# A change to a kernel

A Trainium2 kernel in raw Bass. Each change is traced through the code before it is run; then its result is given, and at the end why.

## The inputs

From the reference program:

~~~python
D_MODEL = 1024
BATCH = 1
SEQ = 256
DEPTH = 2
DEC_BATCH = 8
DEC_SEQ = 4
PAST_LEN = 1024
PAGE_SIZE = 128
N_A_LAYERS = DEPTH // 2
N_B_LAYERS = DEPTH - N_A_LAYERS
N_DENSE = (DEPTH + 1) // 2
N_MOE = DEPTH // 2
A_HEADS = 8
A_DQK = D_MODEL // (2 * A_HEADS)
A_DV = D_MODEL // A_HEADS
A_CHUNK = 64
GATE_CAP = 15.0
A_PROJ = A_HEADS * (2 * A_DQK + 2 * A_DV + 2)
B_HEADS = 8
Q_LORA = 384
KV_LORA = 256
NOPE_DIM = 128
ROPE_DIM = 64
B_DV = 128
ROPE_THETA = 10000.0
Q_BLOCK = 128
SOFTMAX_SCALE = (NOPE_DIM + ROPE_DIM) ** -0.5
D_FF = 2752
N_EXPERTS = 8
TOP_K = 2
D_FF_EXPERT = 3584
EPS = 1e-6
kernel_name = "yoco_mlstm_mla_moe_step"
~~~

The reference program's inputs, by name, type and shape:

~~~text
x_prompt: float32 [1, 256, 1024]
x_sample: float32 [8, 4, 1024]
state_C: float32 [1, 8, 8, 64, 128]
state_n: float32 [1, 8, 8, 64]
state_m: float32 [1, 8, 8]
cache_ckv: float32 [80, 128, 256]
cache_krope: float32 [80, 128, 64]
page_table: int32 [8, 8]
g_norm_a: float32 [1, 1024]
w_in_a: float32 [1, 1024, 3088]
b_gate_a: float32 [1, 16]
g_head_a: float32 [1, 8, 128]
w_out_a: float32 [1, 1024, 1024]
g_kv: float32 [1024]
w_dkv: float32 [1024, 320]
g_ckv: float32 [256]
w_uk: float32 [256, 8, 128]
w_uv: float32 [256, 8, 128]
g_norm_b: float32 [1, 1024]
w_dq: float32 [1, 1024, 384]
g_q: float32 [1, 384]
w_uq: float32 [1, 384, 1536]
w_o_b: float32 [1, 1024, 1024]
g_ffn_d: float32 [1, 1024]
w_gate_d: float32 [1, 1024, 2752]
w_up_d: float32 [1, 1024, 2752]
w_down_d: float32 [1, 2752, 1024]
g_ffn_m: float32 [1, 1024]
w_router: float32 [1, 1024, 8]
w_gate_m: float32 [1, 8, 1024, 3584]
w_up_m: float32 [1, 8, 1024, 3584]
w_down_m: float32 [1, 8, 3584, 1024]
g_final: float32 [1024]
~~~

## The kernel

This version passes the check below. Parts that the changes do not touch are left out, as marked.

~~~python
import math
from contextlib import ExitStack
import concourse.bass as bass
from concourse import mybir
F32 = mybir.dt.float32
I32 = mybir.dt.int32
U32 = mybir.dt.uint32
F32R = mybir.dt.float32r
P = 128
D = 1024
DC = D // P
TP = 256
NB, NS = 8, 4
TS = NB * NS
T = TP + TS
# ... lines 16 to 20 left out
NOPE, ROPE = 128, 64
CKV = 256
CT = CKV // P
# ... lines 24 to 26 left out
PAGE = 128
NPG = 8
PAST = NPG * PAGE
FF = 2752
FT = (FF + P - 1) // P
FLAST = FF - (FT - 1) * P
E = 8
FE = 3584
CW = 512
CE = FE // CW
KD = CW // P
SLOTS = 7
# ... lines 39 to 52 stand in the diff
G0, GROWS = {}, 0
for _name, _rows in GAINS:
    G0[_name] = GROWS
    GROWS += _rows
CONSTS = [("ident", P), ("ones", P), ("pmask", P), ("smask", (NB // 4) * TS), ("cos", T), ("sin", T),
          ("rot", ROPE), ("bsel", NB), ("eps", 1), ("one", 1)]
# ... lines 59 to 65 stand in the diff
    C0[_name] = (CCOLS, _cols)
    CCOLS += _cols
# ... lines 68 to 74 left out
def build(nc, i, out):
# ... lines 76 to 78 left out
    with ExitStack() as ctx:
        ctx.enter_context(nc.allow_non_contiguous_dma(reason="state vectors and gate biases: a few KiB in all"))
        def sb(name, shape, dt=F32):
            return ctx.enter_context(nc.sbuf_tensor(name, shape, dt))
        def sem(name):
# ... lines 84 to 91 stand in the diff
        cs = sb("cs", [P, CCOLS])
        gT = sb("gT", [P, GROWS])
        wg = sb("wg", [P, DC, 2 * H])
        cols = sb("cols", [P, 16])
        tiny = sb("tiny", [H, 32])
        ints = sb("ints", [1, 8], I32)
        pages = sb("pages", [1, NB * NPG], I32)
        with nc.sbuf_tensor("arena", [P, ARENA], F32) as arena:
# ... lines 100 to 109 stand in the diff
        def c(name, rows=P):
            a, n = C0[name]
            return cs[0:rows, a:a + n]
        def mc(name):
            a, n = M0[name]
            return arena[:, MAT + a:MAT + a + n]
        def gain(name, k):
            return gT[:, G0[name] + k:G0[name] + k + 1]
        def area(at, *dims, rows=P):
            n = 1
            for d in dims:
                n *= d
            v = arena[0:rows, at:at + n]
            if len(dims) == 2:
                return v.rearrange("p (a b) -> p a b", a=dims[0])
            if len(dims) == 3:
                return v.rearrange("p (a b d) -> p a b d", a=dims[0], b=dims[1])
            return v
        ident, ones = c("ident"), c("ones")
# ... lines 129 to 184 left out
        acc_sq = area(0, DC, T)
        def stdv(k):
# ... lines 187 to 198 stand in the diff
        rt = area(8192, 544)
        taken = [0]
# ... lines 201 to 205 left out
        lg, mk, pos, oh1, oh2, top, idf = (table(3, E) for _ in range(7))
        gk, cnt, fl, cum, nf, posI = table(3, 2), table(E), table(2 * E), table(2 * E), table(8), table(3, ITEMS + 1)
        sel, part16 = table(EXTRA, 2 * E), table(EXTRA, 2 * E)
        kb, pos2, rB, row, rsel = table(EXTRA), table(3, 2 * E), table(E), table(3, E), table(3, E)
        rowf = table(2, 3)
        wide48 = area(6144, 3, EXTRA, 2 * E)
        idx = sb("idx", [P, 1], U32)
        outrow = sb("outrow", [P, 2, 3], U32)
        idu = sb("idu", [P, 3, 8], U32)
        names = """ld_const ld_x ld_gain ld_tiny ld_wg ld_state ld_ac ld_pages ld_wr ld_gf
# ... lines 216 to 219 left out
            ckv_raw ckv_ready kr_ready cq_raw cq_ready ss2_full std2_ready sq2_ready
            uk_ready qn_ready rr_ready qr_ready rot_full ql_ready
# ... lines 222 to 228 stand in the diff
        ck_full = [sem(f"ck_full{b}") for b in range(NB)]
        cr_full = [sem(f"cr_full{b}") for b in range(NB)]
        w_full = [sem(f"w_full{k}") for k in range(SLOTS)]
        half_full = [sem(f"half_full{k}") for k in range(HALVES)]
# ... lines 233 to 268 left out
        CH = {name: n for n, (name, _) in enumerate(chunks)}
        slot_of = [0, 1, 4, 5, 2, 3, 6] + [n % 4 for n in range(CH["uq0"] + 1 - SLOTS)] + [4, 5, 6, 0]
        arrive, slot_sum, behind = [], [0] * SLOTS, []
        for n, (_, parts) in enumerate(chunks):
# ... lines 273 to 275 left out
        release = {}
# ... lines 277 to 284 left out
        FGU = len(FHALF)
# ... lines 286 to 294 left out
        def f_consumed(h):
            if h < FGU:
                last = min(2 * (h // 2) + 2, FT)
# ... lines 298 to 300 left out
        elsewhere = {"uv": rflat[:, 18688:18688 + 2 * H * DV], "wo0": rflat[:, 20736:20736 + SLOTW],
                     "wo1": arena[:, 13248:13248 + SLOTW]}
        def home(name):
# ... lines 304 to 316 stand in the diff
            return (half_full[place(h % IH)], it * (16 * IH // HALVES) + 16 * (h // HALVES + 1))
        NU = 2 * H
        def filler(u):
            return range(GB * CG * u // NU, GB * CG * (u + 1) // NU)
        def turned_by_a(n):
# ... lines 322 to 333 stand in the diff
            n_ga, n_gd = [0], [0]
            def arrived(name):
                pe.wait_ge(w_full[slot_of[CH[name]]], arrive[CH[name]])
# ... lines 337 to 358 left out
            def split_product(o, a, b, start, stop):
                pe.matmul(o, a[0], b[0], start=start, stop=False)
                pe.matmul(o, a[1], b[0], start=False, stop=False)
                return pe.matmul(o, a[0], b[1], start=False, stop=stop)
            def sum_squares(k, chunks_, sq, first):
                if k:
                    pe.wait_ge(S["std_ready"], k)
                for m in range(chunks_):
                    pe.wait_ge(S["sq_ready"], first + m + 1)
# ... lines 368 to 371 left out
            pe.transpose(bank[4][:, 0:GROWS], Dh[0][0:GROWS, 0:P], ident[0:GROWS, 0:GROWS]).then_inc(S["gt_full"], 1)
# ... lines 373 to 540 left out
            for h in range(FGU, len(FHALF)):
                pe.wait_ge(S["f_lo"], h + 1)
                w = [fview(wpart[:, h % STAGES, part, :], h) for part in range(2)]
                first = (h - FGU) % 2 == 0
# ... lines 545 to 632 left out
            def cache_group(n):
# ... lines 634 to 643 left out
                part, half = g // 2, g % 2
# ... lines 645 to 776 left out
            tri = mc("tri")
            for t0, tn, tt in TOK:
                ins = product(bank[4][:, 32 + tt * E:32 + (tt + 1) * E],
                              [(ones, mk[:, s, :]) for s in range(tt)] + [(tri, mk[:, tt, :])])
            ins = product(bank[4][:, 64:64 + E], [(ones, mk[:, s, :]) for s in range(3)])
# ... lines 782 to 862 stand in the diff
            def link(ins):
                chain[0] += 1
                ins.then_inc(S["dchain"], 1)
                v.wait_ge(S["dchain"], chain[0])
            def low(dst, src, high):
                return v.tensor_tensor(dst, src, high.bitcast(F32), ALU.subtract)
# ... lines 869 to 887 left out
            v.tensor_scalar(tiny[:, 2:4], tiny[:, 0:2], 1.0 / CAP, None, ALU.mult).then_inc(S["bg_ready"], 1)
# ... lines 889 to 904 left out
            def step(row, t):
# ... lines 906 to 925 left out
            v.tensor_scalar(rM, rM, -1.0, None, ALU.mult).then_inc(S["rows_ready"], 1)
# ... lines 927 to 962 left out
            def weights(h):
                v.wait_ge(S["exp_done"], h + 1)
                s, w = bank[2 + h % 2], Wt[h % 2]
                v.tensor_tensor(w[:, 0:TP + P], Dh[h % 2][:, 0:TP + P], s[:, 0:TP + P], ALU.mult)
                v.tensor_tensor(Ws[h % 4], Dh[h % 2][0:TS, TP + P:WM], s[0:TS, TP + P:WM],
                                ALU.mult).then_inc(S["W_made"], 1)
# ... lines 969 to 1030 left out
            def f_split(h):
                name, a0, w = FHALF[h]
                v.wait_ge(S["f_hi"], h + 1)
                dst, high = (fview(wpart[:, h % STAGES, part, :], h) for part in (1, 0))
# ... lines 1035 to 1126 left out
            def p_weights(u):
                keys = (units[u][1] + 1) * P
                p = prob2[u % 2][:, 0:keys]
                v.tensor_scalar(p, p, reciprocal_sum(u, P), None, ALU.mult).then_inc(S["p_ready"], 1)
# ... lines 1131 to 1146 left out
            def cache_evac(n):
                v.wait_ge(S["tp_full"], n + 1)
                j, part, half = n // CG % GB, n % CG // 2, n % 2
# ... lines 1150 to 1161 left out
            def s_out(g, rs):
                v.wait_ge(S["av_full"], g + 1)
                v.tensor_scalar(osb, bank[4][:, 0:CKV], rs, None, ALU.mult).then_inc(S["os_ready"], 1)
            def turned(g):
                v.wait_ge(S["ol_full"], NU + g + 1)
                v.tensor_copy(qls[:, :, g * GB:(g + 1) * GB, :].rearrange("p a b n -> p a (b n)"),
                              bank[2][:, 0:CT * P].rearrange("p (a n) -> p a n", a=CT)).then_inc(S["ol_ready"], 1)
# ... lines 1169 to 1181 left out
            s_weights(1)
            s_out(1, rs)
# ... lines 1184 to 1196 stand in the diff
                    for half in range(2):
                        o = in_d()
# ... lines 1199 to 1205 stand in the diff
                link(v.max(top[:, tt, :], lg[:, tt, :]))
                link(v.max_index(idu[:, tt, :], top[:, tt, :], lg[:, tt, :]))
# ... lines 1208 to 1212 left out
            v.tensor_tensor(mk, mk, mc("valid").unsqueeze(2).to_broadcast([P, 3, E]), ALU.mult).then_inc(S["mask_ready"], 1)
# ... lines 1214 to 1219 left out
            link(v.tensor_copy(posI[:, :, 0:E], pos))
            def one_hots(item):
                for tt in range(3):
# ... lines 1223 to 1231 stand in the diff
            slot_tokens(1)
            link(v.tensor_tensor_scan(cum, fl, mc("kbase"), 0.0, ALU.add, ALU.min))
# ... lines 1234 to 1237 left out
            link(v.tensor_tensor(sel, extras(cum), mc("jidx").rearrange("p (j x) -> p j x", j=EXTRA), ALU.is_equal))
            link(v.tensor_tensor(sel, sel, extras(fl), ALU.mult))
            link(v.tensor_tensor(part16, sel, extras(mc("eidx")), ALU.mult))
            link(v.reduce_sum(nf[:, 1:1 + EXTRA], part16, AX.X))
            v.tensor_copy(ints[0:1, 0:2 + EXTRA], nf[0:1, 0:2 + EXTRA]).then_inc(S["tables_ready"], 1)
            link(v.tensor_tensor(part16, sel, extras(mc("kbase")), ALU.mult))
            link(v.reduce_sum(kb, part16, AX.X))
            link(v.tensor_copy(pos2.rearrange("p a (e k) -> p a e k", k=2), pos.unsqueeze(3).to_broadcast([P, 3, E, 2])))
            link(v.tensor_tensor(wide48, pos2.unsqueeze(2).to_broadcast([P, 3, EXTRA, 2 * E]),
                                 sel.unsqueeze(1).to_broadcast([P, 3, EXTRA, 2 * E]), ALU.mult))
            link(v.reduce_sum(posI[:, :, E:E + EXTRA], wide48, AX.X))
            link(v.tensor_tensor(posI[:, :, E:E + EXTRA], posI[:, :, E:E + EXTRA], kb.unsqueeze(1).to_broadcast([P, 3, EXTRA]),
# ... lines 1250 to 1270 stand in the diff
            for k, oh in enumerate((oh1, oh2)):
                link(v.tensor_tensor(rsel, oh, row, ALU.mult))
# ... lines 1273 to 1299 stand in the diff
                    ins = v.scalar_tensor_tensor(out=acc[0:tn, tt, :], in0=expert_out[0:tn, k, tt, :], scalar=gk[0:tn, tt, k:k + 1],
                                                 in1=acc[0:tn, tt, :], op0=ALU.mult, op1=ALU.add)
# ... lines 1302 to 1304 left out
            for t0, tn, tt in TOK:
                v.wait_ge(S["fin_ss"], tt + 1)
                s = cols[0:tn, 8 + tt:9 + tt]
                link(v.reciprocal(s, s))
                v.scalar_tensor_tensor(out=acc[0:tn, tt, :], in0=acc[0:tn, tt, :], scalar=s, in1=gfin[0:tn, :],
                                       op0=ALU.mult, op1=ALU.mult).then_inc(S["fin_ready"], 1)
        @block.scalar
        def _(a):
# ... lines 1313 to 1318 left out
            def link(ins):
                n_link[0] += 1
                ins.then_inc(S["achain"], 1)
                a.wait_ge(S["achain"], n_link[0])
# ... lines 1323 to 1326 left out
            def high(dst, src):
                return a.activation(dst, src, ACT.Copy)
            def squares(chunks_, src, dst, sem_, first, m0=0):
                for m in range(m0, m0 + chunks_):
                    a.wait_ge(S[sem_], first + m + 1)
# ... lines 1332 to 1344 left out
            for m in range(HP):
                o = in_a()
                a.activation(qT[:, m, :], o[:, 0:T], ACT.Copy, scale=DK ** -0.5).then_inc(S["ga_free"], 1)
# ... lines 1348 to 1360 left out
            def gate_copy(m):
                a.wait_ge(S["og_full"], m + 1)
                a.activation(oT[:, m, :], bank[0][:, 0:T], ACT.Copy).then_inc(S["og_free"], 1)
# ... lines 1364 to 1417 left out
            for h in range(len(FHALF)):
# ... lines 1419 to 1427 left out
                if h % 2 and 3 <= h < FGU + 2:
                    for f in (h - 3, h - 2):
                        rows = P if f < FT - 1 else FLAST
                        a.wait_ge(S["gd_free"], GD_FFN + f + 1)
                        high(hp[0:rows, 0, f, :], sg[f % 3][0:rows, :]).then_inc(S["hp_hi"], 1)
# ... lines 1433 to 1442 left out
            for h in range(H):
# ... lines 1444 to 1447 left out
                a.activation(qn[h % 2], o[:, 0:T], ACT.Copy).then_inc(S["ga_free"], 1)
                o = in_a()
                a.activation(rtmp[h % 2], o[0:ROPE, 0:T], ACT.Copy).then_inc(S["ga_free"], 1)
# ... lines 1451 to 1458 left out
            def cache_evac(n):
                a.wait_ge(S["tp_full"], n + 1)
                j, part, half = n // CG % GB, n % CG // 2, n % 2
# ... lines 1462 to 1470 left out
            def s_weights(g):
                a.wait_ge(S["pt_full"], NU + 3 * g + 1)
                a.activation(PTs[:, 0:4 * P], bank[2][:, :], ACT.Copy).then_inc(S["pta_ready"], 1)
            def uv_evac(h):
                a.wait_ge(S["uv_full"], h + 1)
                a.activation(xn[:, h, 0:TP], bank[h % 2][:, 0:TP], ACT.Copy).then_inc(S["uv_free"], 1)
# ... lines 1477 to 1491 left out
            s_exp(1)
            for h in range(2, H):
# ... lines 1494 to 1539 stand in the diff
                link(a.activation(xtk[0:tn, tt, :], acc[0:tn, tt, :], ACT.Square, accum_out=s))
                a.activation(s, s, ACT.Sqrt, bias=c("eps", tn), scale=1.0 / D).then_inc(S["fin_ss"], 1)
        @block.gpsimd
        def _(g):
# ... lines 1544 to 1548 left out
                g.dma_start(Ce[r:r + DK, j, :, DV], st_n[:, h].rearrange("b k -> k b")).then_inc(S["ld_state"], 16)
            g.wait_ge(S["gates_full"], 1)
# ... lines 1551 to 1557 stand in the diff
                g.dma_start(out[2][0, 0].rearrange("(g a) k v -> a k g v", a=2)[par], Cp[rows, :, 0:DV]).then_inc(S["stored"], 16)
                g.dma_start(out[3][0, 0].rearrange("(g a) k -> a k g", a=2)[par], Cp[rows, :, DV]).then_inc(S["stored"], 16)
# ... lines 1560 to 1566 left out
            def load_rotary(b):
                with g.Fori(0, NPG) as j:
                    page = g.value_load(pages[0:1, bass.ds(j + b * NPG, 1)], min_val=0, max_val=i["cache_krope"].shape[0] - 1)
                    g.dma_start(crk[b][:, bass.ds(j, 1), :],
                                i["cache_krope"][bass.ds(page, 1), :, :].rearrange("g p c -> p g c")).then_inc(cr_full[b], 16)
            g.wait_ge(S["stored"], 16 * STORES_A)
            g.wait_ge(S["gd_full"], GD_FFN + FT)
            g.wait_ge(S["hp_lo"], FT)
# ... lines 1575 to 1580 left out
            g.wait_ge(*release[CH["uk"]])
            load_rotary(5)
            g.wait_ge(S["gd_free"], GD_QL)
            for n, (dst_c, dst_r) in enumerate(((out[5][0], out[6][0]), (out[10], out[11]))):
                for dst, a0, a1 in ((dst_c, 0, CKV), (dst_r, CKV, CKV + ROPE)):
                    if n == 0:
                        g.dma_start(dst.rearrange("(t p) c -> p t c", p=P), ctok[:, 0:2, a0:a1]).then_inc(S["kv_stored"], 16)
                    else:
                        g.dma_start(dst.rearrange("b s c -> (b s) c"), ctok[0:TS, 2, a0:a1]).then_inc(S["kv_stored"], 16)
            g.wait_ge(*release[CH["uq1"]])
# ... lines 1591 to 1594 left out
            g.dma_start(gfin, i["g_final"].rearrange("(a n) -> a n", a=1).to_broadcast([P, D])).then_inc(S["ld_gf"], 16)
            g.dma_start(arena[:, MAT:MAT + MCOLS], i["mconst"]).then_inc(S["ld_gf"], 16)
            g.wait_ge(S["kv_stored"], 64)
# ... lines 1598 to 1604 stand in the diff
            fetch_tokens(1)
            g.wait_ge(S["tables_ready"], 1)
            n_items = g.value_load(ints[0:1, 0:1], min_val=E, max_val=ITEMS)
# ... lines 1608 to 1614 stand in the diff
            for t0, tn, tt in TOK:
                for k in range(2):
                    g.indirect_dma_start(expert_out[0:tn, k, tt, :], None, ys[:, :],
                                         bass.IndirectOffsetOnAxis(ap=outrow[0:tn, k, tt:tt + 1], axis=0)).then_inc(out_full[tt], 16)
# ... lines 1619 to 1621 left out
        def _(sp):
            sp.dma_start(xtok[:, 0, :], i["x_prompt"][0, 0:P, :]).then_inc(S["ld_x"], 16)
            sp.dma_start(xtok[:, 1, :], i["x_prompt"][0, P:TP, :]).then_inc(S["ld_x"], 16)
            sp.dma_start(xtok[0:TS, 2, :], i["x_sample"].rearrange("b s d -> (b s) d")).then_inc(S["ld_x"], 16)
            sp.dma_start(cs[:, :], i["const"]).then_inc(S["ld_const"], 16)
            for name, rows in GAINS:
# ... lines 1628 to 1630 left out
                sp.dma_start(Dh[0][G0[name]:G0[name] + rows, 0:P], src).then_inc(S["ld_gain"], 16)
            def load_cache(b):
                with sp.Fori(0, NPG) as j:
                    page = sp.value_load(pages[0:1, bass.ds(j + b * NPG, 1)], min_val=0, max_val=i["cache_ckv"].shape[0] - 1)
                    sp.dma_start(ctk[b][:, bass.ds(j, 1), :],
                                 i["cache_ckv"][bass.ds(page, 1), :, :].rearrange("g p c -> p g c")).then_inc(ck_full[b], 16)
            for n, (name, parts) in enumerate(chunks):
                if name == "dd4":
                    sp.wait_ge(S["gd_full"], GD_FFN + FT)
                    sp.wait_ge(S["hp_lo"], FT)
                    sp.wait_ge(S["stored"], 16 * STORES_A)
                    sp.wait_ge(S["ld_pages"], 16)
                    load_cache(0)
                    load_cache(1)
                if name == "wo0":
                    for b in range(2, 5):
                        load_cache(b)
                    sp.wait_ge(*release[CH["uk"]])
                    load_cache(5)
                    sp.wait_ge(*release[CH["uq1"]])
                    load_cache(6)
                    sp.wait_ge(S["gd_full"], GD_QL + CT * H)
                    load_cache(7)
                if name in ("wo0", "wo1"):
                    sp.wait_ge(S["av_full"], 1)
                elif name in ("uq1", "uv"):
                    sp.wait_ge(S["gd_full"], GD_CKV)
                elif n >= SLOTS:
                    sp.wait_ge(*release[behind[n]])
                for k, w, at, rows, src in parts:
# ... lines 1661 to 1668 stand in the diff
                    src = w[bass.ds(e, 1), j * CW + half * CW // 2:j * CW + (half + 1) * CW // 2, :]
# ... lines 1670 to 1691 stand in the diff
                item_first(it, it + 1)
            item_rest(E - 1, E - 1)
            def expert(number):
# ... lines 1695 to 1707 stand in the diff
                sp.dma_start(dst, acc[0:tn, tt, :]).then_inc(S["outs"], 16)
            sp.wait_ge(S["outs"], 48)
            sp.wait_ge(S["stored"], 16 * STORES_A)
# ... lines 1711 to 1717 left out
def shape_constants():
# ... lines 1719 to 1722 left out
    parts = {
# ... lines 1724 to 1730 left out
    half = ROPE // 2
# ... lines 1732 to 1734 left out
    pos = np.concatenate([np.arange(TP), PAST + t % NS]).astype(f)
    inv = (f(10000.0) ** (-np.arange(half, dtype=f) / f(half))).astype(f)
    ang = (pos[:, None] * inv[None, :]).astype(f)
    for name, fn in (("cos", np.cos), ("sin", np.sin)):
        tab = fn(ang).astype(f).T
        parts[name] = np.concatenate([tab, tab, np.zeros((P - ROPE, T))])
# ... lines 1741 to 1749 stand in the diff
    tri = np.where(r[:, None] <= r[None, :], 0.0, NEG)
    own = np.full((P, TS), NEG)
# ... lines 1752 to 1778 left out
~~~

## The check

Each version is built for the chip and then run in the instruction-level simulator with its race detector on. The run must end, and the outputs must be finite and agree with the reference within bounds. A version can fail by a data race, a semaphore race, a deadlock, NaN or inf, wrong values, a read of memory that it has not written, or a refusal by the build. The simulator fills memory that was never written with NaN and refuses most reads of bytes that still belong to an earlier tile.

## Change 1, to the kernel above

~~~diff
--- before.py
+++ after.py
@@ -39,14 +39,17 @@
 SLOTW = DC * CW
 ARENA = 18368
 HALFW = SLOTW // 2
-HALVES = 7
+HALVES = 14
 STAGES = 3
-ORDER = [("gate", 0), ("up", 0)] + [(kind, j + (kind != "down")) for j in range(CE - 1) for kind in ("gate", "up", "down")]
-ORDER += [("down", CE - 1)]
-IH = 2 * len(ORDER)
+TCAP = 96
+STRIPS = TCAP // 32
+GATED = [[(kind, j, half) for half in range(2) for kind in ("gate", "up")] for j in range(CE)]
+DOWNS = [[("down", j, half) for half in range(2)] for j in range(CE)]
+ORDER = GATED[0] + sum((GATED[j + 1] + DOWNS[j] for j in range(CE - 1)), []) + DOWNS[CE - 1]
+IH = len(ORDER)
 EPS = 1e-6
 NEG = -1e30
-EXTRA = 4
+EXTRA = 5
 ITEMS = E + EXTRA
 GAINS = [("g_norm_a", DC), ("g_head_a", H), ("g_ffn_d", DC), ("g_kv", DC), ("g_norm_b", DC), ("g_ffn_m", DC),
          ("g_ckv", CT), ("g_q", QT)]
@@ -59,7 +62,7 @@
 GB = 4
 GROUPS = NB // GB
 CG = 6
-MCONSTS = [("tri", P), ("iota", P), ("eidx", 2 * E), ("kbase", 2 * E), ("jidx", 4 * 2 * E), ("ebase", E), ("xbase", E),
+MCONSTS = [("tri", P), ("iota", P), ("eidx", 2 * E), ("kbase", 2 * E), ("jidx", EXTRA * 2 * E), ("ebase", E), ("xbase", E),
            ("tok", 3), ("valid", 3)]
 C0, CCOLS = {}, 0
 for _name, _cols in CONSTS:
@@ -84,8 +87,9 @@
             return ctx.enter_context(nc.semaphore(name))
         with nc.sbuf_tensor("ring", [P, SLOTS, SLOTW], F32) as ring:
             pass
-        mring = sb("mring", [P, HALVES, HALFW])
-        sb("gap", [P, 4 * SLOTW - HALVES * HALFW])
+        with nc.sbuf_tensor("mring", [P, HALVES, HALFW], F32) as mring:
+            pass
+        sb("slots03", [P, 4 * SLOTW])
         wpart = sb("wpart", [P, STAGES, 2, HALFW], F32R)
         xT = sb("xT", [P, DC, T])
         xn = sb("xn", [P, DC, T])
@@ -100,10 +104,7 @@
             pass
         with nc.sbuf_tensor("ffparts", [P, 2 * (FT + DC) * T], F32R) as ffparts:
             pass
-        sb("below", [P, ARENA - 3 * D - 4 * CW])
-        ybuf = sb("ybuf", [P, D])
-        xgp = sb("xgp", [P, 2, D], F32R)
-        hhp = sb("hhp", [P, 2, 2, CW], F32R)
+        sb("below", [P, ARENA])
         bank = [ctx.enter_context(nc.psum_tensor(f"bank{n}", [P, 512], F32)) for n in range(5)]
         wide = ctx.enter_context(nc.psum_tensor("wide", [P, 3 * 512], F32))
         bank += [wide[:, 512 * n:512 * (n + 1)] for n in range(3)]
@@ -187,12 +188,15 @@
             return den if k == 0 else area(9600 if 2 <= k <= 4 else 6912, T)
         acc = area(0, 3, D)
         xtk = area(3072, 3, D)
-        xg = [xgp[:, part, :].rearrange("p (a b) -> p a b", a=DC) for part in range(2)]
+        ybuf = area(13248, D)
+        xg = area(14272, DC, TCAP)
+        hhT = [area(15040, KD, TCAP), area(15424, KD, TCAP)]
+        ub = [area(15808, CW), area(16320, CW)]
         hh = [area(7168, CW), area(7680, CW)]
         Pm = area(10240, 3, P)
         xgt = area(3072, D)
         xs = nc.dram_tensor("xs", [T, D], F32, kind="Internal").ap()
-        ys = nc.dram_tensor("ys", [ITEMS * P, D], F32, kind="Internal").ap()
+        ys = nc.dram_tensor("ys", [ITEMS * TCAP, D], F32, kind="Internal").ap()
         expert_out = mring[:, 3:6, :].rearrange("p h n -> p (h n)").rearrange("p (k t n) -> p k t n", k=2, t=3)
         gfin = area(9216, D)
         sl = [area(6144, CW), area(6656, CW)]
@@ -222,7 +226,7 @@
             sc_full max_ready p_exp p_ready pt_full pt_ready pta_ready ol_full ol_ready av_full os_ready tp_full tpa_free tpd_free
             uv_full uv_free uvs_full uvs_ready
             lg_full mask_ready rank_full tables_ready p_made
-            f_hi f_lo f_used xp_hi xp_lo hp_hi hp_lo hi_ready lo_ready used silu_done hh_hi xg_hi y_hi gu_done misc_full m_full xg_ready gk_exp fin_ss kv_stored misc_free y_free
+            f_hi f_lo f_used xp_hi xp_lo hp_hi hp_lo used silu_done y_hi gu_done turn_full turn_free slot_full tok_full xg_ready gk_exp fin_ss kv_stored y_free
             xs_stored idx_made xgt_full y_stored acc_ready
             dchain achain fin_sq fin_ready outs""".split()
         S = {n: sem(n) for n in names}
@@ -304,13 +308,6 @@
             return elsewhere.get(name, ring[:, slot_of[CH[name]], :])
         def wview(name, k, n):
             return home(name)[:, 0:k * n].rearrange("p (c n) -> p c n", c=k)
-        SHARED = CE + 1 + 2
-        def shared_at(it, use):
-            return it * SHARED + 3 + use + 1
-        def freed_at(it, use):
-            return it * (SHARED - 1) + 2 + use + 1
-        def turn_use(j):
-            return j if j == 0 else j + 1
         def place(h):
             return h % HALVES
         def loaded(it, h):
@@ -322,12 +319,8 @@
             return n + 1 if n < GB * CG else GB * CG + (n - GB * CG) // 2 + 1
         def turned_by_d(n):
             return (n - GB * CG - 1) // 2 + 1
-        def stage(h):
-            return h % STAGES
-        def turn_at(j):
-            return 2 * ORDER.index(("gate", j + 1)) + 1 if j < CE - 1 else 2 * ORDER.index(("down", j - 1)) + 1
-        def after(kind, j):
-            return STAGES + 2 * (ORDER.index((kind, j)) + 1)
+        def consumed(steps):
+            return ORDER.index(steps[-1]) + 1
         block = ctx.enter_context(nc.Block())
         @block.tensor
         def _(pe):
@@ -782,81 +775,73 @@
             ins.then_inc(S["rank_full"], 1)
             def slots():
                 for t0, tn, tt in TOK:
-                    ins = pe.matmul(bank[7][:, 0:1], Pm[0:tn, tt, :], mc("tok")[0:tn, tt:tt + 1], start=(tt == 0), stop=(tt == 2))
-                ins.then_inc(S["misc_full"], 1)
-            def tokens(half):
+                    ins = pe.matmul(bank[7][0:TCAP, CW - 1:CW], Pm[0:tn, tt, 0:TCAP], mc("tok")[0:tn, tt:tt + 1], start=(tt == 0), stop=(tt == 2))
+                ins.then_inc(S["slot_full"], 1)
+            def tokens():
+                for m in range(DC):
+                    ins = pe.transpose(bank[(7, 1)[m // 4]][:, m % 4 * TCAP:(m % 4 + 1) * TCAP],
+                                       xgt[0:TCAP, m * P:(m + 1) * P], ident[0:TCAP, 0:TCAP])
+                ins.then_inc(S["tok_full"], 1)
+            def strip(q):
+                return slice(32 * q, 32 * q + 32)
+            def twin_products(oX, oY, x, wA, wB, first, last):
+                for c in range(2):
+                    for q in range(STRIPS):
+                        pe.matmul(oX[strip(q), :], x[:, c, strip(q)], wA[c], start=(first and c == 0), stop=(last and c == 1))
+                    pe.matmul(oX[strip(3), :], x[:, c, strip(2)], wB[c], start=(first and c == 0), stop=(last and c == 1))
                 for q in range(4):
-                    m = half * 4 + q
-                    ins = pe.transpose(bank[6 + half][:, q * P:(q + 1) * P], xgt[:, m * P:(m + 1) * P], ident)
-                ins.then_inc(S["misc_full"], 1)
+                    ins = pe.matmul(oY[strip(q), :], x[:, q // 2, strip(q % 2)], wB[q // 2], start=first, stop=last)
+                return ins
             pe.wait_ge(S["p_made"], 1)
             slots()
+            pe.wait_ge(S["idx_made"], 1)
             pe.wait_ge(S["xgt_full"], 16)
-            tokens(0)
-            tokens(1)
+            tokens()
             pe.wait_ge(S["tables_ready"], 1)
             n_items = pe.value_load(ints[0:1, 0:1], min_val=E, max_val=ITEMS)
-            def free(it, use):
-                if use == 1:
-                    pe.wait_ge(S["xg_ready"], it + 1)
-                else:
-                    pe.wait_ge(S["misc_free"], freed_at(it, use - 2 + (use == 0)))
             with pe.Fori(0, n_items) as it:
-                def parts(h, a):
-                    pe.wait_ge(S["lo_ready"], it * IH + h + 1)
-                    return [wpart[:, stage(h), part, :].rearrange("p (c n) -> p c n", c=a) for part in range(2)]
-                def rows(kind, j, o, between=None):
-                    for half in range(2):
-                        if half and between:
-                            between()
-                        w = parts(2 * ORDER.index((kind, j)) + half, DC // 2)
-                        for q in range(DC // 2):
-                            m = half * DC // 2 + q
-                            ins = split_product(o, [x[:, m, :] for x in xg], [p[:, q, :] for p in w], m == 0, m == DC - 1)
-                        ins.then_inc(S["used"], 1)
-                def gate(j, between=None):
-                    pe.wait_ge(S["gu_done"], it * CE + 1 + max(0, j - 1))
-                    rows("gate", j, bank[j % 2][:, :], between)
-                def up(j, between=None):
-                    rows("up", j, bank[2 + j % 2][:, :], between)
+                def weights(step, chunks_):
+                    h = ORDER.index(step)
+                    pe.wait_ge(*loaded(it, h))
+                    return mring[:, place(h), :].rearrange("p (c n) -> p c n", c=chunks_)
+                def gate_up(j, half):
+                    if half == 0:
+                        pe.wait_ge(S["gu_done"], it * CE + 1 + max(0, j - 1))
+                    wg_, wu = (weights(step, DC // 2) for step in GATED[j][2 * half:2 * half + 2])
+                    for c in range(0, DC // 2, 2):
+                        m = half * DC // 2 + c
+                        ins = twin_products(bank[j % 2], bank[2 + j % 2], xg[:, m:m + 2, :], [wg_[:, c + n, :] for n in range(2)],
+                                            [wu[:, c + n, :] for n in range(2)], m == 0, m == DC - 2)
+                    ins.then_inc(S["used"], 2)
                 def turn(j):
                     pe.wait_ge(S["gu_done"], it * CE + 1 + j + 1)
-                    free(it, turn_use(j))
                     for q in range(KD):
-                        ins = pe.transpose(bank[6 + turn_use(j) % 2][:, q * P:(q + 1) * P], hh[j % 2][:, q * P:(q + 1) * P], ident)
-                    ins.then_inc(S["misc_full"], 1)
+                        ins = pe.transpose(bank[6 + j % 2][:, q * TCAP:(q + 1) * TCAP], hh[j % 2][0:TCAP, q * P:(q + 1) * P],
+                                           ident[0:TCAP, 0:TCAP])
+                    ins.then_inc(S["turn_full"], 1)
                 def down(j):
-                    pe.wait_ge(S["misc_free"], freed_at(it, turn_use(j)))
-                    for half in range(2):
-                        w = parts(2 * ORDER.index(("down", j)) + half, KD // 2)
-                        for q in range(KD // 2):
-                            m = half * KD // 2 + q
-                            for n in range(2):
-                                ins = split_product(bank[4 + n][:, :],
-                                                    [hhp[:, j % 2, part, m * P:(m + 1) * P] for part in range(2)],
-                                                    [p[:, q, n * CW:(n + 1) * CW] for p in w],
-                                                    j == 0 and m == 0, j == CE - 1 and m == KD - 1)
+                    pe.wait_ge(S["turn_free"], it * CE + j + 1)
+                    for half, step in enumerate(DOWNS[j]):
+                        w = weights(step, KD // 2)
+                        ins = twin_products(bank[4], bank[5], hhT[j % 2][:, 2 * half:2 * half + 2, :], [w[:, n, 0:CW] for n in range(2)],
+                                            [w[:, n, CW:D] for n in range(2)], j == 0 and half == 0, j == CE - 1 and half == 1)
                         ins.then_inc(S["used"], 1)
-                pe.wait_ge(S["misc_free"], freed_at(it, -1))
-                gate(0, lambda: pe.wait_ge(S["xg_ready"], it + 1))
-                up(0)
+                pe.wait_ge(S["xg_ready"], it + 1)
+                gate_up(0, 0)
+                gate_up(0, 1)
                 for j in range(CE - 1):
-                    gate(j + 1)
+                    gate_up(j + 1, 0)
                     turn(j)
-                    up(j + 1)
+                    gate_up(j + 1, 1)
                     if j == 0:
                         pe.wait_ge(S["p_made"], it + 2)
-                        free(it, 1)
                         slots()
                         pe.wait_ge(S["y_free"], it + 1)
                     down(j)
                 turn(CE - 1)
                 pe.wait_ge(S["xgt_full"], it * 16 + 32)
-                free(it, SHARED - 2)
-                tokens(0)
+                tokens()
                 down(CE - 1)
-                free(it, SHARED - 1)
-                tokens(1)
         @block.vector
         def _(v):
             chain = [0]
@@ -1184,13 +1169,8 @@
             turned(1)
             v.wait_ge(S["uvs_full"], 1)
             v.tensor_copy(xn[:, :, TP:T], bank[3][:, 0:H * TS].rearrange("p (h t) -> p h t", h=H)).then_inc(S["uvs_ready"], 1)
-            def split(it, h):
-                v.wait_ge(S["hi_ready"], it * IH + h + 1)
-                low(wpart[:, stage(h), 1, :], mring[:, place(h % IH), :], wpart[:, stage(h), 0, :]).then_inc(S["lo_ready"], 1)
             for m in range(DC):
                 add_residual(m)
-                if 4 <= m < 4 + STAGES:
-                    split(0, m - 4)
             normalise(5, DC, xT, "g_ffn_m", xn, "xn_ready")
             for dst in (xtk, acc):
                 for t0, tn, tt in TOK:
@@ -1199,7 +1179,7 @@
                         free_d(v.tensor_copy(dst[0:tn, tt, half * CW:(half + 1) * CW], o[0:tn, :]))
             v.wait_ge(S["lg_full"], 1)
             v.wait_ge(S["ld_gf"], 32)
-            link(v.memset(rt[:, 0:408], 0.0))
+            link(v.memset(rt[:, :], 0.0))
             link(v.tensor_copy(lg[:, 0:2, :], bank[4][:, 0:2 * E].rearrange("p (a b) -> p a b", a=2)))
             link(v.tensor_copy(lg[0:TS, 2, :], bank[4][0:TS, 2 * E:3 * E]))
             for tt in range(3):
@@ -1223,9 +1203,8 @@
                     ins = v.tensor_scalar(Pm[:, tt, :], mc("iota"), posI[:, tt, item], None, ALU.is_equal)
                 return ins
             def slot_tokens(full):
-                v.wait_ge(S["misc_full"], full)
-                v.tensor_scalar(idx[:, :], bank[7][:, 0:1], float(T - 1), None, ALU.min).then_inc(S["idx_made"], 1)
-                v.memset(cols[0:1, 15:16], 0.0).then_inc(S["misc_free"], 1)
+                v.wait_ge(S["slot_full"], full)
+                v.tensor_scalar(idx[0:TCAP, :], bank[7][0:TCAP, CW - 1:CW], float(T - 1), None, ALU.min).then_inc(S["idx_made"], 1)
             one_hots(slice(0, 1)).then_inc(S["p_made"], 1)
             pairs = lambda a: a.rearrange("p (e k) -> p e k", k=2)
             link(v.tensor_tensor(pairs(fl), cnt.unsqueeze(2).to_broadcast([P, E, 2]), pairs(mc("kbase")), ALU.is_gt))
@@ -1250,21 +1229,21 @@
                                  ALU.subtract))
             v.wait_ge(S["tables_ready"], 1)
             n_items = v.value_load(ints[0:1, 0:1], min_val=E, max_val=ITEMS)
-            def take_tokens(half, count):
-                v.wait_ge(S["xg_hi"], count)
-                cut = slice(half * CW, (half + 1) * CW)
-                low(xgp[:, 1, cut], bank[6 + half][:, :], xgp[:, 0, cut]).then_inc(S[("misc_free", "xg_ready")[half]], 1)
-            take_tokens(0, 1)
-            take_tokens(1, 2)
+            def take_tokens(count):
+                v.wait_ge(S["tok_full"], count)
+                for half in range(2):
+                    ins = v.tensor_copy(xg[:, half * DC // 2:(half + 1) * DC // 2, :],
+                                        bank[(7, 1)[half]][:, 0:4 * TCAP].rearrange("p (a b) -> p a b", a=4))
+                ins.then_inc(S["xg_ready"], 1)
             v.memset(cols[0:1, 12:13], 0.0).then_inc(S["gu_done"], 1)
-            v.memset(cols[0:1, 11:12], 0.0).then_inc(S["used"], STAGES)
             v.memset(cols[0:1, 13:14], 0.0).then_inc(S["y_free"], 1)
+            take_tokens(1)
             v.wait_ge(S["gk_exp"], 1)
             link(v.tensor_scalar(gk[:, :, 0:1], gk[:, :, 1:2], 1.0, None, ALU.add))
             link(v.reciprocal(gk[:, :, 0:1], gk[:, :, 0:1]))
             link(v.tensor_tensor(gk[:, :, 1:2], gk[:, :, 1:2], gk[:, :, 0:1], ALU.mult))
-            link(v.scalar_tensor_tensor(out=rB, in0=pairs(cum)[:, :, 0], scalar=float(P), in1=mc("xbase"), op0=ALU.mult, op1=ALU.add))
-            link(v.tensor_scalar(row, pos, float(P), None, ALU.is_ge))
+            link(v.scalar_tensor_tensor(out=rB, in0=pairs(cum)[:, :, 0], scalar=float(TCAP), in1=mc("xbase"), op0=ALU.mult, op1=ALU.add))
+            link(v.tensor_scalar(row, pos, float(TCAP), None, ALU.is_ge))
             link(v.tensor_tensor(row, row, rB.unsqueeze(1).to_broadcast([P, 3, E]), ALU.mult))
             link(v.tensor_tensor(row, row, pos, ALU.add))
             link(v.tensor_tensor(row, row, mc("ebase").unsqueeze(1).to_broadcast([P, 3, E]), ALU.add))
@@ -1273,27 +1252,25 @@
                 link(v.reduce_sum(rowf[:, k, :], rsel, AX.X))
             link(v.tensor_scalar(outrow[:, :, :], rowf, 0.0, None, ALU.max))
             with v.Fori(0, n_items) as it:
-                for h in range(STAGES, IH + STAGES):
-                    split(it, h)
-                    for j in range(CE):
-                        first = 2 * ORDER.index(("up", j))
-                        if h == first + 3:
-                            v.wait_ge(S["silu_done"], it * CE + j + 1)
-                            v.wait_ge(S["used"], it * IH + after("up", j))
-                            v.tensor_tensor(hh[j % 2], sl[j % 2], bank[2 + j % 2][:, :], ALU.mult).then_inc(S["gu_done"], 1)
-                        if h == min(turn_at(j) + 3, IH - 1):
-                            v.wait_ge(S["hh_hi"], it * CE + j + 1)
-                            low(hhp[:, j % 2, 1, :], bank[6 + turn_use(j) % 2][:, :], hhp[:, j % 2, 0, :]).then_inc(S["misc_free"], 1)
-                    if h == 6:
-                        one_hots(bass.ds(it + 1, 1)).then_inc(S["p_made"], 1)
-                    if h == 11:
-                        slot_tokens(shared_at(it, 1))
-                    if h == IH:
-                        take_tokens(0, it * 2 + 3)
-                    if h == IH + 1:
-                        v.wait_ge(S["y_hi"], it + 1)
-                        v.tensor_copy(ybuf[:, CW:D], bank[5][:, :]).then_inc(S["y_free"], 1)
-                        take_tokens(1, it * 2 + 4)
+                def hidden(j):
+                    u = ub[j % 2]
+                    v.wait_ge(S["silu_done"], it * CE + j + 1)
+                    link(v.tensor_tensor(u[0:64, :], u[0:64, :], bank[2 + j % 2][0:64, :], ALU.add))
+                    v.tensor_tensor(hh[j % 2][0:TCAP, :], sl[j % 2][0:TCAP, :], u[0:TCAP, :], ALU.mult).then_inc(S["gu_done"], 1)
+                def turned(j):
+                    v.wait_ge(S["turn_full"], it * CE + j + 1)
+                    v.tensor_copy(hhT[j % 2], bank[6 + j % 2][:, 0:KD * TCAP].rearrange("p (a b) -> p a b", a=KD)).then_inc(S["turn_free"], 1)
+                hidden(0)
+                one_hots(bass.ds(it + 1, 1)).then_inc(S["p_made"], 1)
+                for j in range(1, CE):
+                    turned(j - 1)
+                    if j == 1:
+                        slot_tokens(it + 2)
+                    hidden(j)
+                turned(CE - 1)
+                take_tokens(it + 2)
+                v.wait_ge(S["y_hi"], it + 1)
+                v.tensor_tensor(ybuf[0:64, CW:D], ybuf[0:64, CW:D], bank[5][0:64, :], ALU.add).then_inc(S["y_free"], 1)
             for t0, tn, tt in TOK:
                 v.wait_ge(out_full[tt], 32)
                 for k in range(2):
@@ -1494,46 +1471,26 @@
                 uv_evac(h)
             s_weights(1)
             squares(4, xT, acc_sq, "gd_free", GD_MOE - DC)
-            for name in ("uv", "wo0"):
-                a.wait_ge(*release[CH[name]])
-            for h in range(STAGES):
-                a.wait_ge(*loaded(0, h))
-                high(wpart[:, stage(h), 0, :], mring[:, place(h), :]).then_inc(S["hi_ready"], 1)
             squares(4, xT, acc_sq, "gd_free", GD_MOE - DC, 4)
             root(5, D)
             a.wait_ge(S["mask_ready"], 2)
             a.activation(gk[:, :, 1:2], gk[:, :, 1:2], ACT.Exp).then_inc(S["gk_exp"], 1)
-            def take_tokens(half, full, count):
-                a.wait_ge(S["misc_full"], full)
-                a.activation(xgp[:, 0, half * CW:(half + 1) * CW], bank[6 + half][:, :], ACT.Copy).then_inc(S["xg_hi"], 1)
-            def split(it, h):
-                a.wait_ge(*loaded(it, h))
-                a.wait_ge(S["used"], it * IH + h + 1)
-                a.activation(wpart[:, stage(h), 0, :], mring[:, place(h % IH), :], ACT.Copy).then_inc(S["hi_ready"], 1)
             a.wait_ge(S["kv_stored"], 64)
-            take_tokens(0, shared_at(0, -2), 1)
-            take_tokens(1, shared_at(0, -1), 2)
             a.wait_ge(S["tables_ready"], 1)
             n_items = a.value_load(ints[0:1, 0:1], min_val=E, max_val=ITEMS)
             with a.Fori(0, n_items) as it:
-                for h in range(STAGES, IH + STAGES):
-                    split(it, h)
-                    for j in range(CE):
-                        first = 2 * ORDER.index(("gate", j))
-                        if h == first + 3:
-                            a.wait_ge(S["used"], it * IH + after("gate", j))
-                            a.wait_ge(S["gu_done"], it * CE + 1 + max(0, j - 1))
-                            a.activation(sl[j % 2], bank[j % 2][:, :], ACT.Silu).then_inc(S["silu_done"], 1)
-                        if h == min(turn_at(j) + 3, IH - 1):
-                            a.wait_ge(S["misc_full"], shared_at(it, turn_use(j)))
-                            a.activation(hhp[:, j % 2, 0, :], bank[6 + turn_use(j) % 2][:, :], ACT.Copy).then_inc(S["hh_hi"], 1)
-                    if h == IH:
-                        take_tokens(0, shared_at(it, SHARED - 2), it * 2 + 3)
-                    if h == IH + 1:
-                        a.wait_ge(S["used"], it * IH + after("down", CE - 1))
-                        a.wait_ge(S["y_stored"], it * 16 + 16 * EXTRA)
-                        a.activation(ybuf[:, 0:CW], bank[4][:, :], ACT.Copy).then_inc(S["y_hi"], 1)
-                        take_tokens(1, shared_at(it, SHARED - 1), it * 2 + 4)
+                def open_gate(j):
+                    a.wait_ge(S["used"], it * IH + consumed(GATED[j]))
+                    a.activation(ub[j % 2][0:64, :], bank[2 + j % 2][64:P, :], ACT.Copy)
+                    a.activation(ub[j % 2][64:TCAP, :], bank[j % 2][TCAP:P, :], ACT.Copy)
+                    a.activation(sl[j % 2][0:TCAP, :], bank[j % 2][0:TCAP, :], ACT.Silu).then_inc(S["silu_done"], 1)
+                for j in range(CE):
+                    open_gate(j)
+                a.wait_ge(S["used"], it * IH + IH)
+                a.wait_ge(S["y_stored"], it * 16 + 16 * EXTRA)
+                a.activation(ybuf[0:64, CW:D], bank[5][64:P, :], ACT.Copy)
+                a.activation(ybuf[64:TCAP, CW:D], bank[4][TCAP:P, :], ACT.Copy)
+                a.activation(ybuf[0:TCAP, 0:CW], bank[4][0:TCAP, :], ACT.Copy).then_inc(S["y_hi"], 1)
             for t0, tn, tt in TOK:
                 a.wait_ge(S["acc_ready"], tt + 1)
                 s = cols[0:tn, 8 + tt:9 + tt]
@@ -1551,7 +1508,7 @@
             g.dma_start(wg[:, :, 0:E], rows_of(i["w_router"][0], 0, E)).then_inc(S["ld_wr"], 16)
             g.wait_ge(S["ld_const"], 16)
             for n in range(E, ITEMS):
-                g.dma_start(ys[n * P:(n + 1) * P, :], cs[:, 0:D]).then_inc(S["y_stored"], 16)
+                g.dma_start(ys[n * TCAP:(n + 1) * TCAP, :], cs[0:TCAP, 0:D]).then_inc(S["y_stored"], 16)
             g.wait_ge(S["st_free"], HP)
             for par in range(2):
                 rows = slice(par * DK, (par + 1) * DK)
@@ -1598,7 +1555,7 @@
             def fetch_tokens(count):
                 g.wait_ge(S["xs_stored"], 48)
                 g.wait_ge(S["idx_made"], count)
-                g.indirect_dma_start(xgt, None, xs[:, :], bass.IndirectOffsetOnAxis(ap=idx[:, 0:1], axis=0)).then_inc(S["xgt_full"], 16)
+                g.indirect_dma_start(xgt[0:TCAP, :], None, xs[:, :], bass.IndirectOffsetOnAxis(ap=idx[0:TCAP, 0:1], axis=0)).then_inc(S["xgt_full"], 16)
             for t0, tn, tt in TOK:
                 g.wait_ge(S["gd_free"], GD_MOE + 2 * tt + 2)
                 g.dma_start(xs[t0:t0 + tn, :], xtk[0:tn, tt, :]).then_inc(S["xs_stored"], 16)
@@ -1608,7 +1565,7 @@
             with g.Fori(2, n_items + 2) as it:
                 fetch_tokens(it)
                 g.wait_ge(S["y_free"], it)
-                g.dma_start(ys[bass.ds(it * P - 2 * P, P), :], ybuf[:, :]).then_inc(S["y_stored"], 16)
+                g.dma_start(ys[bass.ds(it * TCAP - 2 * TCAP, TCAP), :], ybuf[0:TCAP, :]).then_inc(S["y_stored"], 16)
             g.wait_ge(S["y_stored"], n_items * 16 + 16 * EXTRA)
             g.tensor_tensor(cols[32:33, 15:16], c("one", 1), c("one", 1), ALU.add)
             g.wait_ge(S["xs_stored"], 48)
@@ -1661,8 +1618,8 @@
                     dst = home(name)[0:rows, at:at + k * w].rearrange("p (c n) -> p c n", c=k)
                     sp.dma_start(dst, src).then_inc(w_full[slot_of[n]], 16)
             def expert_half(e, h):
-                kind, j = ORDER[h // 2]
-                w, a, half = i[f"w_{kind}_m"][0], HALFW // CW if kind != "down" else KD // 2, h % 2
+                kind, j, half = ORDER[h]
+                w, a = i[f"w_{kind}_m"][0], HALFW // CW if kind != "down" else KD // 2
                 if kind != "down":
                     src = w[bass.ds(e, 1), half * D // 2:(half + 1) * D // 2, j * CW:(j + 1) * CW]
                 else:
@@ -1670,22 +1627,22 @@
                 sp.dma_start(mring[:, place(h), :].rearrange("p (c n) -> p c n", c=a),
                              src.rearrange("e (c p) n -> p (e c) n", p=P)).then_inc(half_full[place(h)], 16)
             def item_rest(it, e):
-                h0 = 2 * ORDER.index(("down", 0))
                 for h in range(HALVES, IH):
-                    if h != h0:
-                        sp.wait_ge(S["lo_ready"], it * IH + h - HALVES + 1)
-                        expert_half(e, h)
-                    if h == h0 + 1:
-                        expert_half(e, h0)
-            def item_first(it, e, halves=range(HALVES)):
-                for h in halves:
-                    sp.wait_ge(S["lo_ready"], it * IH + IH + h - HALVES + 1)
+                    sp.wait_ge(S["used"], it * IH + h - HALVES + 1)
                     expert_half(e, h)
-            for h in range(HALVES):
-                if place(h) * HALFW < GB * (CT + 1) * PAST:
+            def item_first(it, e):
+                for h in range(HALVES):
+                    sp.wait_ge(S["used"], it * IH + IH + h - HALVES + 1)
+                    expert_half(e, h)
+            for h in [*range(9), 13, 9, 10, 11, 12]:
+                if h < 6:
                     sp.wait_ge(S["sc_full"], NU + GROUPS)
                 else:
                     sp.wait_ge(S["av_full"], GROUPS)
+                if h == 9:
+                    sp.wait_ge(*release[CH["uv"]])
+                if 10 <= h < 13:
+                    sp.wait_ge(*release[CH["wo0"]])
                 expert_half(0, h)
             with sp.Fori(0, E - 1) as it:
                 item_rest(it, it)
@@ -1695,13 +1652,11 @@
                 return sp.value_load(ints[0:1, number], min_val=0, max_val=E - 1)
             sp.wait_ge(S["tables_ready"], 1)
             n_items = sp.value_load(ints[0:1, 0:1], min_val=E, max_val=ITEMS)
-            item_first(E - 1, expert(slice(1, 2)), range(STAGES))
             with sp.If(n_items > E):
                 with sp.Fori(E, n_items) as it:
-                    e, following = expert(bass.ds(it - (E - 1), 1)), expert(bass.ds(it - (E - 2), 1))
-                    item_first(it - 1, e, range(STAGES, HALVES))
+                    e = expert(bass.ds(it - (E - 1), 1))
+                    item_first(it - 1, e)
                     item_rest(it, e)
-                    item_first(it, following, range(STAGES))
             for t0, tn, tt in TOK:
                 sp.wait_ge(S["fin_ready"], tt + 1)
                 dst = out[0][0, t0:t0 + tn, :] if tt < 2 else out[1].rearrange("b s d -> (b s) d")
@@ -1741,9 +1696,9 @@
     const = np.concatenate([parts[n] for n, _ in CONSTS], axis=1).astype(f)
     m = {
         "tri": np.where(r[:, None] <= r[None, :], 1.0, 0.0), "iota": np.tile(r, (P, 1)),
-        "eidx": np.tile(np.arange(2 * E) // 2, (P, 1)), "kbase": np.tile(P * (1 + np.arange(2 * E) % 2), (P, 1)),
-        "jidx": np.tile(np.repeat(np.arange(EXTRA), 2 * E), (P, 1)), "ebase": np.tile(P * np.arange(E), (P, 1)),
-        "xbase": np.tile(P * (E - 1 - np.arange(E)), (P, 1)), "tok": np.stack([r, r + P, r + TP], axis=1),
+        "eidx": np.tile(np.arange(2 * E) // 2, (P, 1)), "kbase": np.tile(TCAP * (1 + np.arange(2 * E) % 2), (P, 1)),
+        "jidx": np.tile(np.repeat(np.arange(EXTRA), 2 * E), (P, 1)), "ebase": np.tile(TCAP * np.arange(E), (P, 1)),
+        "xbase": np.tile(TCAP * (E - 1 - np.arange(E)), (P, 1)), "tok": np.stack([r, r + P, r + TP], axis=1),
         "valid": np.stack([np.ones(P), np.ones(P), r < TS], axis=1),
     }
     mconst = np.concatenate([m[n] for n, _ in MCONSTS], axis=1).astype(f)
~~~

### Trace

1. Hunks in order.
 - Constants: `HALVES` 7→14, `TCAP`=96, `STRIPS`=3, `ORDER` now lists single halves, `EXTRA` 4→5, `jidx` widened.
 - `mring` becomes a view over `slots03` plus `wpart`; `below` takes the whole arena span.
 - `ybuf`, `xg`, `hhT`, `ub` move into the arena; `ys` has `ITEMS * TCAP` rows.
 - Semaphores: the hi/lo and misc families go; `turn_full turn_free slot_full tok_full` come.
 - PE: 32-row strips on banks 0-5; turns on banks 6/7; tokens on banks 7/1; slot on bank 7 column 511.
 - Vector, scalar, gpsimd, sync: matching loops. Host constants scale by `TCAP`.

2. Space. Four slots of 4096 replace 7·2048 plus a gap of 2048: 16384 words both times. `below` is 18368, the former sum. There is no SBUF growth. `mring` needs 14·2048 = 28672 = 16384 + `wpart`'s 3·2·2048, so it ends where `wpart` ends. Net semaphores: +7 for `half_full`, minus 7 names, plus 4. The full name list is left out, so the total cannot be formed.

3. Arena. `ybuf` 13248-14272, `xg` to 15040, `hhT` to 15808, `ub` to 16832; all disjoint and below 18368. They lie in `wo1` (13248-17344), whose reads on PE precede the logits and the first `tok_full`. `MAT` is left out; `MCOLS` grows by 16.

4. Tables in `rt` (544), if `table` pads nothing: 168+6+8+16+16+8+42 = 264; `sel` and `part16` 160 → 424; `kb` 5, `pos2` 48, `rB` 8, `row` 24, `rsel` 24 → 533; `rowf` 6 → 539. It fits, and the memset now covers all of `rt`. `ints` holds 8 and receives 7; `nf` holds 8. `wide48` (6144-6384) overlaps `sl`, yet the first Silu needs `used`, hence `xg_ready`, which `take_tokens(1)` raises after the `wide48` work.

5. Are five extras enough? There are 2·288 = 576 assignments. An extra starts at count 97, a second at 193. Six extras cost at least 3·193 = 579 > 576. An expert's count is at most 288 = 3·96. Enough.

6. Row numbers. Extra j sits at item 8+j and holds pos−96, so row = 96(7+j)+pos. The code gives 96·cum + 96(7−e) + pos + 96e, the same with zero-based `cum`, as comparison with `jidx` needs. The cum adjustment is left out and unchanged. A second extra, j+1 with pos−192, lands on the same formula. `posI` has 14 columns; `it + 1` reaches at most 13.

7. Strip arithmetic. oX strips 0-2 accumulate wA for tokens 0-95 over c=0,1; oX strip 3 is wB for tokens 64-95. oY strips 0,1 are wB chunk 0 for tokens 0-63, strips 2,3 chunk 1. ACT copies `bank[2 + j % 2][64:P]` to `ub[0:64]` and `bank[j % 2][TCAP:P]` to `ub[64:96]`; vector adds `[0:64]`. Complete. Down has the same shape: `bank[5]` halves are summed, `bank[4][96:128]` gives rows 64-95.

8. Does one `start` erase another strip? The Trainium skill's PSUM page limits the clear to bank × written quadrant. Each strip is one quadrant and starts once: c==0 of m==0 for oX, `start=first` for oY, whose quadrants see one matmul per call. Output starts 0/32/64/96 are legal column tiles. The stationary operand is [128,32], the moving one [128,512]. ACT and vector operands start at 0, 64 or 96 with 96, 64 or 32 partitions.

9. `used`. IH = 28+14 = 42. PE order gate_up(j+1,0), turn, gate_up(j+1,1), down(j) matches `ORDER`. `consumed(GATED[0])`=4, [1]=8, [2]=14; increments 2,2,2,2,1,1,2,2 reach 4, 8, 14. The final wait is 42(it+1).

10. Loads. 42/14 = 3 loads per place per item, 48 counts. h=0 waits 48it+16, h=14 waits 48it+32, h=41 waits 48it+48. `item_rest` at h=14 waits used 42it+1; the increment of 2 meets it once both halves are consumed. Items 0-7 are first+rest; each extra does `item_first(it-1)` then `item_rest(it)`; `it=8` reads `ints[1]`, `it=12` reads `ints[5]`. Exactly n_items loads, so none is pending over `expert_out`.

11. Bank 7. Initial `slots()` → `idx_made` 1 → `tokens()` → `xg_ready` 1. In the loop: turn(0) uses bank 6; slots writes column 511 of bank 7; vector reads it before hidden(1); turn(1) waits gu_done 7it+3, raised by hidden(1). turn(5) is read by turned(5), and down(5) waits that `turn_free` before turn(6) and tokens. Closed.

12. Bank 1 as token bank: gate 5 was read by Silu(5), hence before gu_done of hidden(5). gate_up(1) of the next item follows the `xg_ready` wait. Gate banks: gate_up(2) waits 7it+2, hidden(0); closed.

13. Buffers. `hh[j%2]`: hidden(j) follows turned(j-1), hence turn(j-2). `hhT[0]`: turned(2) waits turn_full for turn(2), issued after down(1), and matmuls complete in order. `ub`/`sl`: open_gate(j) follows gate_up(j), which waited for hidden(j-2). `link` guards the `u` read-after-write. `xg` is rewritten after `tokens()`, behind all gates. `Pm`: each one_hots follows the earlier `slot_full`.

14. Output. ACT waits y_stored 16it+80; five initial stores give 80. Vector adds after `y_hi`; gpsimd waits y_free 2 for item 0, with the seed 1. PE waits y_free it+1 before down(0). Can ACT and vector meet in bank 5? No: vector waits `y_hi`, on ACT's last copy in a strict FIFO.

15. Token fetch. fetch 2 waits idx_made 2, after slots in item 0, after the first tokens. `xgt[0:96]` is written and `xgt[0:TCAP]` read. The closing fetch is consumed by the last tokens.

16. First loads. `uv` at 18688-20736 touches halves 9,10; `wo0` at 20736-24832 touches 10,11,12. Half 9 waits uv's release, 10-12 wo0's. Halves 0-5 keep the score wait, which matches 12288 = 6·2048. Half 8 (16384-18432) waits av_full; sync already waited `release[CH["uq1"]]`. Half 13 (26624-28672) waits only `av_full` 2. The layout there during attention (`osb`, `PTs`, `qls`) is left out, so a reader later than the last AV product cannot be excluded or shown.

17. No printed fault was found. The riskiest new access is the early DMA into halves 8 and 13, closed as far as printed by `sp.wait_ge(S["av_full"], GROUPS)`; next is bank 7's triple use, closed by the `gu_done` wait in `turn(1)`. A race in the unseen ring layout is the remaining danger. The forecast is a pass.

Verdict before the run: it passes the check (chance of passing: 77 in 100).

### Result

The version failed with a data race.

~~~text
RaceCondition: Single-core race (core 0)
READ(arena) without proper synchronization with prior op WRITE(arena) which is DVE instruction #654, but this READ is only synchronized with DVE instructions through #652.
Prior Instruction I-5423 : DVE TensorTensor wait:S[silu_done]>=R[DVE_tmp_5420] out=[dt.float32@arena_set+15808:[[18368, 64], [1, 512]]] in=[dt.float32@arena_set+15808:[[18368, 64], [1, 512]], dt.float32@bank2_set:[[512, 64], [1, 512]]] op=AluOpType.add  update:S[dchain]++1
Current Instruction I-5425 : DVE TensorTensor wait:S[dchain]>=153 out=[dt.float32@arena_set+7168:[[18368, 96], [1, 512]]] in=[dt.float32@arena_set+6144:[[18368, 96], [1, 512]], dt.float32@arena_set+15808:[[18368, 96], [1, 512]]] op=AluOpType.mult  update:S[gu_done]++1
~~~

## Trying a fix

The message names two DVE instructions: the add, I-5423, writes `ub[0]` at arena offset 15808, and the multiply, I-5425, reads it behind `S[dchain]>=153`. That threshold is fixed, while the `silu_done` wait takes a register. `link` raises `chain[0]` when the code is built, seven times for the loop body, yet `v.Fori(0, n_items)` raises `dchain` seven times per item. From the second item 153 was already reached, so the wait holds nothing. "Through #652" fits `hidden(0)` there: two token copies, the `ybuf` add, then add #654. Step 13 trusted this `link`, which `hidden` brought into the loop. The `link` calls after the loop fall behind likewise. One repair is a count that grows with `it`; taking `link` out of `hidden` mends both places.

~~~diff
--- before.py
+++ after.py
@@ -228,5 +228,5 @@
             lg_full mask_ready rank_full tables_ready p_made
             f_hi f_lo f_used xp_hi xp_lo hp_hi hp_lo used silu_done y_hi gu_done turn_full turn_free slot_full tok_full xg_ready gk_exp fin_ss kv_stored y_free
-            xs_stored idx_made xgt_full y_stored acc_ready
+            xs_stored idx_made xgt_full y_stored acc_ready u_whole
             dchain achain fin_sq fin_ready outs""".split()
         S = {n: sem(n) for n in names}
@@ -1256,5 +1256,6 @@
                     u = ub[j % 2]
                     v.wait_ge(S["silu_done"], it * CE + j + 1)
-                    link(v.tensor_tensor(u[0:64, :], u[0:64, :], bank[2 + j % 2][0:64, :], ALU.add))
+                    v.tensor_tensor(u[0:64, :], u[0:64, :], bank[2 + j % 2][0:64, :], ALU.add).then_inc(S["u_whole"], 1)
+                    v.wait_ge(S["u_whole"], it * CE + j + 1)
                     v.tensor_tensor(hh[j % 2][0:TCAP, :], sl[j % 2][0:TCAP, :], u[0:TCAP, :], ALU.mult).then_inc(S["gu_done"], 1)
                 def turned(j):
~~~

Each add raises `u_whole` once, so `it * CE + j + 1` is reached only when the add of this item and this `j` has completed; the multiply then follows it in every item. With no `link` left in the loop, `dchain` again equals `chain[0]` for the final reciprocals. The cost is one more semaphore, and the left-out names hide the total. Later items, the extras and the closing gather may still hide a fault, but the printed counts close. Chance of passing: 83 in 100.

The patched version passed the check.

The run confirms that a count growing with `it` orders the multiply behind its add, and that nothing hidden behind this race fails the check; the patched version was not run on a chip. The patch cures the fault. It costs one further semaphore and gives up no part of the change: strips, `TCAP` and single-half loads stay. No run tested the effect on the `link` calls after the loop alone.

## Why change 1 failed

The rule: a wait whose threshold is a Python number is built once; in a `Fori` loop whose body raises that semaphore in every trip and never lowers or clears it, it can hold only in the first, since later trips find the count already reached. It follows from the body of `link`, which has no `it` term. Before the change no `link` call was printed in the vector loop, and its printed waits scaled with `it`.

The Trainium skill's VectorE page says that DRAIN does not make a same-engine read-after-write safe, and reports measured stale tail columns. A chip could thus multiply stale `u` (not run).

The trace in hindsight. Step 13 went wrong: "`link` guards the `u` read-after-write." It took the helper by name and never evaluated its wait in a second trip, although steps 9 and 10 did exactly that for `used` and the loads. Writing `dchain` for trip two, already seven past the count at loop entry against constants one to seven past it, would have shown the race.

Step 17 fell with it: the fault stood in printed lines, in `hidden` and `link`, so "the unseen ring layout" was not the remaining danger, and the forecast of a pass was false. It ranked the DMA into halves 8 and 13, then bank 7, as the riskiest accesses. The patched version keeps both unchanged and passes, so neither failed in the check. The table sum of 539, the 579 bound, the 42 halves and the `y_stored` count of 80 recount correctly.

To carry over. When a change calls a helper that waits on a Python-side counter inside a hardware loop such as `Fori`, compute the semaphore and the wait for the second trip, and the count left for users after the loop.
